# A change to a kernel

A Trainium2 kernel in raw Bass. Each change is traced through the code before it is run; then its result is given, and at the end why.

## The inputs

From the reference program:

~~~python
D_MODEL = 2048
BATCH = 1
SEQ = 512
DEPTH = 1
CTX_LEN = 256
GRID_W = 64
N_DIR = 2
D_MIX = D_MODEL
SSD_WIDTH = D_MIX // 2
GDN_WIDTH = D_MIX - SSD_WIDTH
SSD_HEAD_DIM = 64
SSD_HEADS = SSD_WIDTH // SSD_HEAD_DIM
SSD_GROUPS = 2
SSD_HEADS_PER_GROUP = SSD_HEADS // SSD_GROUPS
SSD_STATE = 128
SSD_CONV_DIM = SSD_WIDTH + 2 * SSD_GROUPS * SSD_STATE
GDN_HEAD_DIM = 128
GDN_HEADS = GDN_WIDTH // GDN_HEAD_DIM
GDN_CONV_DIM = 3 * GDN_WIDTH
CONV_K = 5
CHUNK = 128
EPS = 1e-6
OFF_XBC = D_MIX
OFF_DT = OFF_XBC + SSD_CONV_DIM
OFF_QKV = OFF_DT + N_DIR * SSD_HEADS
OFF_BETA = OFF_QKV + GDN_CONV_DIM
OFF_ALPHA = OFF_BETA + N_DIR * GDN_HEADS
IN_DIM = OFF_ALPHA + N_DIR * GDN_HEADS
DEPTH_2 = 2
PLE_DIM = 256
N_EVEN = (DEPTH_2 + 1) // 2
N_ODD = DEPTH_2 // 2
CHUNK_2 = 64
CONV_W = 4
A_DK = 128
A_WIDTH = D_MODEL // 2
A_HEADS = A_WIDTH // A_DK
A_DV = A_WIDTH // A_HEADS
A_QK = A_HEADS * A_DK
B_WIDTH = D_MODEL // 2
B_BLOCK = 128
B_BLOCKS = B_WIDTH // B_BLOCK
LRU_C = 8.0
def setup_inputs(seed=0):
    out = dict(first_inputs(seed))
    for name, value in second_inputs(seed + 1).items():
        if name != "x":
            out[name + "_2"] = value
    return out
def setup_inputs(seed=0):
    import zlib
    import numpy as np
    out = dict(_drawn_inputs(seed))
    spreads = {}
    factors = {'ctx': 3.457,
     'c_ctx': 4.806,
     'b_ada': 4.068,
     'post_norm_w': 3.183,
     'conv_ssd_b': 6.318,
     'ssd_d': 4.496,
     'ssd_norm_w': 3.596,
     'gdn_norm_w': 6.105,
     'e_norm_2': 4.794,
     'a_lb_logits_2': 8.0,
     'a_norm_2': 8.0,
     'b_conv_b_2': 3.45,
     'b_b_r_2': 8.0,
     'b_b_i_2': 5.551,
     'o_norm_2': 6.565,
     'c_conv_b_2': 200.0,
     'c_b_i_2': 64.0,
     'c_norm_2': 30.631,
     'ple_norm_2': 39.088,
     'final_norm_2': 20.534}
    for name, (base, spread) in spreads.items():
        noise = np.random.default_rng([zlib.crc32(name.encode()), seed]).standard_normal(out[name].shape)
        drawn = base * np.exp(spread * noise) if base else spread * noise
        out[name] = jnp.asarray(drawn.astype(out[name].dtype))
    for name, factor in factors.items():
        out[name] = (out[name] * factor).astype(out[name].dtype)
    return out
~~~

## The kernel

This version passes the check below. Parts that the changes do not touch are left out, as marked.

~~~python
from contextlib import ExitStack
import numpy as np
import concourse.bass as bass
from concourse import mybir
F32 = mybir.dt.float32
F32R = mybir.dt.float32r
ALU = mybir.AluOpType
ACT = mybir.ActivationFunctionType
AX = mybir.AxisListType
EXP_LN = "natural_log_exp_and_others"
P = 128
D = 2048
KD = D // P
LAT = 512
CTX = 256
TOK = CTX + LAT
GRID_W = 64
EPS = 1e-6
CHUNKS = TOK // P
# ... lines 20 to 25 left out
        before = nc.snapshot_sems()
# ... lines 27 to 30 left out
def stay_busy(pe, bank, tile, count):
    for _ in range(count):
        pe.matmul(bank[:, 0:P], tile[:], tile[:], start=True, stop=True)
class Sig:
    def __init__(self, sem, per=1, base=0):
        self.sem, self.per, self.base = sem, per, base
    def value(self, it, n):
        return it * self.per + (self.base + n)
# ... lines 39 to 78 left out
    ident, ones, neg = consts["ident"], consts["ones"], consts["neg"]
    with ExitStack() as ctx:
        def sb(name, *shape):
            return ctx.enter_context(nc.sbuf_tensor("gdn_" + name, [P, *shape], F32))
# ... lines 83 to 85 left out
        bank = [ctx.enter_context(nc.psum_tensor(f"gdn_bank{i}", [P, 512], F32)) for i in range(8)]
# ... lines 87 to 126 left out
        z_loaded, stored = sem("z_loaded"), sem("stored")
        squared, sums, norm_ln, inv_norm, normed = sem("squared"), sem("sums"), sem("norm_ln"), sem("inv_norm"), sem("normed")
# ... lines 129 to 866 left out
GW = HPG * SSD_P
# ... lines 868 to 874 left out
ROWS = [
    [("b_ada", 48), ("pre_norm_w", 16), ("post_norm_w", 16), ("conv_ssd_b", 12), ("ssd_norm_w", 8), ("gdn_norm_w", 1)],
    [("conv_ssd_w", 60), ("c_conv_w_2", 64)],
    [("conv_gdn_w", 120)],
    [("e_norm_2", 16), ("o_norm_2", 16), ("final_norm_2", 16), ("ple_norm_2", 32), ("a_norm_2", 8), ("c_norm_2", 16),
     ("b_conv_b_2", 8), ("b_b_r_2", 8), ("b_b_i_2", 8)],
# ... lines 881 to 895 left out
def columns(cols, name, lo=0, n=None):
    for t, tile in enumerate(ROWS):
        at = 0
        for key, rows in tile:
# ... lines 900 to 904 left out
def opening_stage(nc, a, consts, cols, vec, x, x_inv, c_act, c_pad, u, tok, rows, sq, sum_sq, w_small, w_parts, h_dram, kept, raw, w, lead):
    GROUP = 4
    WIDE = GROUP * P
    TILES = TOK // P
    RING, ROWS_IN = len(w), 4
# ... lines 910 to 914 left out
    with ExitStack() as ctx:
        def sb(name, *shape, dt=F32):
            return ctx.enter_context(nc.sbuf_tensor("mod_" + name, [P, *shape], dt))
        def sem(name):
            return nc.alloc_semaphore("mod_" + name)
        ident, ones = consts["ident"], consts["ones"]
# ... lines 921 to 928 left out
        acc = [ctx.enter_context(nc.psum_tensor(f"mod_acc{i}", [P, WIDE], F32)) for i in range(2)]
# ... lines 930 to 934 left out
        c_loaded, c_set, w_in = sem("c_loaded"), sem("c_set"), [sem(f"w_in{i}") for i in range(RING)]
# ... lines 936 to 939 left out
        normed, hi_set, lo_set = sem("normed"), sem("hi_set"), sem("lo_set")
# ... lines 941 to 1137 left out
        def _(dve):
# ... lines 1139 to 1233 left out
            for g in range(1, len(GROUPS) // 2):
                columns_of(2 * g + 1)
                low(range(GROUP * g, GROUP * (g + 1)))
                if g + 1 < len(GROUPS) // 2:
                    columns_of(2 * g + 2)
                    first(range(GROUP * (g + 1), GROUP * (g + 2)))
# ... lines 1240 to 1251 stand in the diff
        self.loads, self.sums = 0, 0
    def place(self, n):
        return n // (KD // self.ROWS), n % (KD // self.ROWS) * self.ROWS
    def load(self, sp, upto):
        while self.loads < min(upto, self.pieces):
            n = self.loads
            m, k0 = self.place(n)
            if n >= 2:
                sp.wait_ge(self.summed, self.ROWS * (n - 1))
            at = 2 * D + m * self.WIDE
            sp.dma_start(self.w[n % 2][:], self.w_v[:, k0:k0 + self.ROWS, at:at + self.WIDE]).then_inc(self.w_in[n % 2], 16)
            self.loads += 1
# ... lines 1264 to 1277 left out
    def columns_of(self, pe, bank):
        pe.wait_ge(self.summed, self.ROWS * self.pieces)
        for b in range(KD):
            last = pe.matmul(bank[:, b:b + 1], self.acc[:, b * P // self.WIDE, b * P % self.WIDE:b * P % self.WIDE + P],
                             self.consts["ones"][:, 0:1], start=True, stop=True)
        last.then_inc(self.ready, 1)
# ... lines 1284 to 1288 left out
class FirstWeights:
    def __init__(self, nc, chunks, lows):
        self.chunks, self.lows, self.tiles = chunks, lows, None
        self.w_in = [nc.alloc_semaphore(f"first_w_in{r}") for r in range(len(chunks))]
        self.hi_set, self.lo_set = nc.alloc_semaphore("first_w_hi_set"), nc.alloc_semaphore("first_w_lo_set")
    def load(self, sp, r):
        sp.dma_start(self.tiles[0][r][:], self.chunks[r]).then_inc(self.w_in[r], 16)
    def split_high(self, act):
        for r in range(len(self.chunks)):
            act.wait_ge(self.w_in[r], 16)
            act.activation(self.tiles[1][r][:], self.tiles[0][r][:], ACT.Copy).then_inc(self.hi_set, 1)
    def split_low(self, dve):
        dve.sem_inc(self.lo_set, len(self.chunks))
        for r in range(self.lows):
# ... lines 1303 to 1308 stand in the diff
        self.w, self.col0, self.blocks, self.kind, self.dst = w, col0, blocks, kind, dst
        self.func, self.taps, self.bias, self.extra = func, taps, bias, extra
        self.rounds = blocks // 4
# ... lines 1312 to 1319 stand in the diff
    KC = kd // C
    R = C
# ... lines 1322 to 1325 left out
    with ExitStack() as ctx:
        def sb(nm, *shape, dt=F32):
            return ctx.enter_context(nc.sbuf_tensor(f"{name}_{nm}", [P, *shape], dt))
        def sem(nm):
            return nc.alloc_semaphore(f"{name}_{nm}")
        tokens = lat0 + LAT
# ... lines 1332 to 1339 stand in the diff
        w_in, hi_s, lo_s = lead.w_in, lead.hi_set, lead.lo_set
        done_s, evac_s = sem("chunk_done"), sem("evacuated")
        tap_s, out_s = sem("taps"), sem("out_set")
        stored_s = [sem("stored0"), sem("stored1")]
# ... lines 1344 to 1346 left out
        plan, blocks_done, taps_done, outs_done, stores_done = [], 0, 0, 0, 0
# ... lines 1348 to 1384 left out
        def _(sp):
            def body(g, pl, it, final):
                w_v = g.w.rearrange("(k p) n -> p k n", p=P)
                for j in range(2 * C):
# ... lines 1389 to 1391 left out
                    sp.wait_ge(lo_s, pl["lo"].value(it, j + 1 - R))
                    sp.dma_start(w[j % R][:], w_v[:, c * KC:(c + 1) * KC, bass.ds(it * (2 * PAIR) + (g.col0 + q * PAIR), PAIR)]
                                 ).then_inc(w_in[j % R], 16)
                    if gate is not None and j == C:
                        if g is segments[0] and it == 0:
# ... lines 1397 to 1402 stand in the diff
                for j in range(2 * C):
                    q, c = j // C, j % C
# ... lines 1405 to 1410 stand in the diff
                    for kk in range(KC):
                        k = c * KC + kk
                        first, end = k == 0, k == kd - 1
# ... lines 1414 to 1421 left out
                        for i in range(2):
# ... lines 1423 to 1426 left out
                            if g.context[q]:
                                context = acc[q][i][1][:, 0:lat0]
                                pe.matmul(context, wh, c_hi[:, k, :], start=first, stop=False)
                                pe.matmul(context, wh, c_lo[:, k, :], start=False, stop=False)
                                pe.matmul(context, wl, c_hi[:, k, :], start=False, stop=end)
# ... lines 1432 to 1441 stand in the diff
                b, blk = s % 2, it * 4 + s
                if g.kind in ("conv5", "conv4"):
                    act.wait_ge(out_s, pl["out"].value(it, s + 1))
                elif g.kind in ("act", "sig2", "tok"):
                    act.wait_ge(evac_s, pl["evac"].value(it, s + 1))
# ... lines 1447 to 1459 left out
                else:
                    act.dma_start(g.dst[blk], out_b[b][:, 0, lat0:tokens]).then_inc(stored_s[b], 16)
            def body(g, pl, it, final):
                for q in range(2):
                    for c in range(C if not (final and q == 1) else 0):
                        j = (q + 1) * C + c
                        r = j % R
# ... lines 1467 to 1473 stand in the diff
                                act.activation(raw[b][:, 0:lat0], acc[q][b][1][:, 0:lat0], ACT.Copy)
                            act.activation(raw[b][:, lat0:tokens], acc[q][b][0][:, :], ACT.Copy).then_inc(evac_s, 1)
                    for b in range(2):
# ... lines 1477 to 1497 left out
                        elif g.kind == "keep":
                            act.activation(g.dst[:, bass.ds(blk, 1), :].rearrange("p o t -> p (o t)"), bank[:, :],
                                           ACT.Copy).then_inc(evac_s, 1)
                        elif g.kind == "gate":
                            act.wait_ge(out_s, pl["out"].value(it, s - 1) + 2)
# ... lines 1503 to 1510 stand in the diff
            dve.sem_inc(stored_s[0], 16)
            dve.sem_inc(stored_s[1], 16)
            if any(g.kind == "gate" for g in segments):
                dve.sem_inc(out_s, 2)
# ... lines 1515 to 1517 left out
            def taps(g, pl, it, s):
# ... lines 1519 to 1529 left out
                for j in (0, 1, 3, 4) if g.kind == "conv5" else (0, 1, 2):
# ... lines 1531 to 1546 left out
                    else:
                        dve.scalar_tensor_tensor(mixed[b][:, -off:LAT], raw[b][:, 0:LAT + off], weight(j),
                                                 mixed[b][:, -off:LAT], ALU.mult, ALU.add).then_inc(tap_s, 1)
                        n += 1
            def body(g, pl, it, final):
                for q in range(2):
                    for c in range(C if not (final and q == 1) else 0):
                        j = (q + 1) * C + c
# ... lines 1555 to 1560 stand in the diff
                        if g.kind in ("conv5", "conv4"):
                            taps(g, pl, it, s)
                            if gate is not None and s % 2 == 1:
                                gate.sum(dve, gate_pieces(g, it) - (1 if s == 1 else 0))
# ... lines 1565 to 1585 left out
        def _(pool):
            for c in range(C if x_in_dram else 0):
                if c >= 2:
                    pool.wait_ge(x_lo_set, c - 1)
# ... lines 1590 to 1595 stand in the diff
        self.kind, self.w, self.col, self.dst = kind, w, col, dst
        self.k_rows, self.kd = k_rows, kd
        self.acc, self.rows_set = acc, rows_set
        self.func, self.taps, self.bias, self.free, self.acc_free = func, taps, bias, free, acc_free
        self.width = {"tok": 2 * P, "wide": 4 * P}.get(kind, P)
        self.banks_free = banks_free
        self.finishes = kind in ("act", "conv4", "sig2")
        self.stores = stores
class Lead:
    def __init__(self, nc, name, chunks):
        self.chunks = chunks
        self.first, self.rest = range(len(chunks) - 1), range(len(chunks) - 1, len(chunks))
        self.w_in = [nc.alloc_semaphore(f"{name}_w_in{r}") for r in range(len(chunks))]
        self.hi_set, self.lo_set = nc.alloc_semaphore(f"{name}_hi_set"), nc.alloc_semaphore(f"{name}_lo_set")
    def place(self, slots, total):
        ring = len(slots[0])
        last = sorted((total - 1 - (total - 1 - r) % ring, r) for r in range(len(self.chunks)))
        self.last_use = [m for m, _ in last]
        self.w, self.w_hi, self.w_lo = ([tiles[r] for _, r in last] for tiles in slots)
    def load(self, sp, lo_set):
        for j, (w, k0, rows, col, width) in enumerate(self.chunks):
            sp.wait_ge(lo_set, self.last_use[j] + 1)
            sp.dma_start(self.w[j][:].rearrange("p (k n) -> p k n", k=rows),
                         w.rearrange("(k p) n -> p k n", p=P)[:, k0:k0 + rows, col:col + width]).then_inc(self.w_in[j], 16)
    def split_high(self, act, chunk_done, chunks):
        for j in chunks:
            act.wait_ge(self.w_in[j], 16)
            act.wait_ge(chunk_done, self.last_use[j] + 1)
            act.activation(self.w_hi[j][:], self.w[j][:], ACT.Copy).then_inc(self.hi_set, 1)
    def split_low(self, dve, chunks):
        for j in chunks:
            dve.wait_ge(self.hi_set, j + 1)
            dve.tensor_tensor(self.w_lo[j][:], self.w[j][:], self.w_hi[j][:].bitcast(F32), ALU.subtract).then_inc(self.lo_set, 1)
class Projection:
    CHUNK = 4 * P
    def __init__(self, nc, ctx, name, x, jobs, ring, inv, inv_col=None, acc=None, abreast=(), slots=None, lead=None, ahead=None):
        self.ahead = ahead or 2 * ring
        self.x_hi, self.x_lo = x
        self.jobs, self.ring, self.inv, self.inv_col = jobs, ring, inv, inv_col
        def sem(nm):
            return nc.alloc_semaphore(f"{name}_{nm}")
        def sb(nm, dt):
            return [ctx.enter_context(nc.sbuf_tensor(f"{name}_{nm}{r}", [P, self.CHUNK], dt)) for r in range(ring)]
        if lead is not None:
            slots = lead.w, lead.w_hi, lead.w_lo
        self.w, self.w_hi, self.w_lo = slots or (sb("w", F32), sb("w_hi", F32R), sb("w_lo", F32R))
        self.total = sum(job.kd for job in jobs)
        self.acc = acc or [[ctx.enter_context(nc.psum_tensor(f"{name}_acc{q}{i}", [P, 512], F32)) for i in range(2)] for q in range(2)]
        self.finish_no, self.store_no = [], []
        stored, finished = [0, 0], 0
# ... lines 1646 to 1662 left out
        self.chunks, self.chunk_of, self.job_end, self.chunk_end = [], {}, {}, {}
# ... lines 1664 to 1673 left out
            self.w_in, self.hi_set, self.lo_set = [sem(f"w_in{r}") for r in range(ring)], sem("hi_set"), sem("lo_set")
        self.x_set, self.evacuated, self.tapped = sem("x_set"), sem("evacuated"), sem("tapped")
        self.finished, self.stored = sem("finished"), [sem("stored0"), sem("stored1")]
# ... lines 1677 to 1705 left out
    def load_weights(self, sp, upto):
        while self.loads < min(upto, len(self.chunks)):
            m = self.loads
            job, k0, rows = self.chunks[m]
            if m >= self.ring:
                sp.wait_ge(self.lo_set, m - self.ring + 1)
            k0 = k0 if job.k_rows is None else job.k_rows[k0 // rows]
            src = job.w.rearrange("(k p) n -> p k n", p=P)[:, k0:k0 + rows, job.col:job.col + job.width]
            sp.dma_start(self.w[m % self.ring][:].rearrange("p (k n) -> p k n", k=rows), src
                         ).then_inc(self.w_in[m % self.ring], 16)
            self.loads += 1
# ... lines 1717 to 1790 left out
    def split_high(self, act, upto):
        while self.his < min(upto, len(self.chunks)):
            m = self.his
            act.wait_ge(self.w_in[m % self.ring], 16 * (m // self.ring + 1))
            if m >= self.ring:
                act.wait_ge(self.chunk_done, m - self.ring + 1)
            act.activation(self.w_hi[m % self.ring][:], self.w[m % self.ring][:], ACT.Copy).then_inc(self.hi_set, 1)
            self.his += 1
    def split_low(self, eng, upto):
        while self.los < min(upto, len(self.chunks)):
            m = self.los
            eng.wait_ge(self.hi_set, m + 1)
            eng.tensor_tensor(self.w_lo[m % self.ring][:], self.w[m % self.ring][:], self.w_hi[m % self.ring][:].bitcast(F32),
                              ALU.subtract).then_inc(self.lo_set, 1)
            self.los += 1
# ... lines 1806 to 1831 left out
        acc = self.accumulator(n)
# ... lines 1833 to 1875 left out
        self.a, self.raw, self.gdn_tabs, self.ssd_tabs, self.cum_rows, self.consts = a, raw, gdn_tabs, ssd_tabs, cum_rows, consts
        NS, NG = self.NS, self.NG = 2 * SSD_H, 2 * GDN_H
        N = self.N = NS + NG
        def sb(name, *shape):
            return ctx.enter_context(nc.sbuf_tensor("fg_" + name, [P, *shape], F32))
# ... lines 1881 to 1891 left out
        self.done = 0
    def load(self, sp):
        a, NS, N = self.a, self.NS, self.N
        for dst, ssd, gdn in ((self.bias, "ssd_dt_bias", "gdn_dt_bias"), (self.rate, "ssd_a_log", "gdn_a_log")):
            sp.dma_start(dst[:, 0:NS], a[ssd].rearrange("l d h -> l (d h)").to_broadcast([P, NS])).then_inc(self.loaded, 16)
            sp.dma_start(dst[:, NS:N], a[gdn].rearrange("l d h -> l (d h)").to_broadcast([P, self.NG])).then_inc(self.loaded, 16)
# ... lines 1898 to 1908 left out
        NS, NG, N, raw, x, soft, log_a, beta = self.NS, self.NG, self.N, self.raw, self.x, self.soft, self.log_a, self.beta
# ... lines 1910 to 1971 left out
class SsdSlots:
    LAST = 20
    def __init__(self, total):
        order, self.before = [], {}
        def put(item, steps):
            order.append(item)
# ... lines 1978 to 1985 stand in the diff
            for i in range(ADDS):
                put(("add", g, i), 4)
# ... lines 1988 to 2000 left out
            self.at[item] = passed
# ... lines 2002 to 2009 stand in the diff
    ident, ones, neg = consts["ident"], consts["ones"], consts["neg"]
    with ExitStack() as ctx:
        def sb(name, *shape):
            return ctx.enter_context(nc.sbuf_tensor("ssd_" + name, [P, *shape], F32))
        def sem(name):
            return nc.alloc_semaphore("ssd_" + name)
# ... lines 2016 to 2021 left out
        bank = [ctx.enter_context(nc.psum_tensor(f"ssd_bank{i}", [P, 512], F32)) for i in range(8)]
# ... lines 2023 to 2025 left out
            halves = early.enter_context(nc.sbuf_tensor("ssd_halves", [P, SSD_G, LC, 2, 2, HPG], F32))
# ... lines 2027 to 2030 left out
        stored, z_stored = sem("stored"), sem("z_stored")
        jobs = []
        for g in range(SSD_G):
            for b in range(GB):
# ... lines 2035 to 2041 stand in the diff
        xw_set, add_ready, h_decayed, h_set, xdt_set = sem("xw_set"), sem("add_ready"), sem("h_decayed"), sem("h_set"), sem("xdt_set")
# ... lines 2043 to 2045 left out
        sums, inv_ln, inv_set, normed = sem("sums"), sem("inv_ln"), sem("inv_set"), sem("normed")
        z_set, z_out_set = sem("z_set"), sem("z_out_set")
        hi_set, halves_set, halves_turned, split_set = sem("hi_set"), sem("halves_set"), sem("halves_turned"), sem("split_set")
# ... lines 2049 to 2056 left out
        def _(sp):
            def load(g):
                if g > 0:
                    sp.wait_ge(y_gated, LC * g)
                sp.dma_start(x_in[:], xbcT[g * GB:(g + 1) * GB].rearrange("b p t -> p b t")).then_inc(loaded, 16)
                sp.dma_start(b_in[:], xbcT[g + 8]).then_inc(loaded, 16)
                sp.dma_start(c_in[:], xbcT[g + 10, :, CTX:TOK]).then_inc(loaded, 16)
            def store(g):
                for b in range(GB):
                    sp.wait_ge(normed, GB * g + b + 1)
                    sp.dma_start(yT[g * GB + b], y[:, b, :]).then_inc(stored, 16)
            def store_z(g, blocks=range(GB)):
                for b in blocks:
                    sp.wait_ge(z_out_set, GB * g + b + 1)
                    sp.dma_start(zT[SSD_H // 2 + g * GB + b], z_out[:, b, :]).then_inc(z_stored, 16)
# ... lines 2072 to 2081 stand in the diff
            proj.sp_upto(sp, slots.at[("y", 0, 2 * LC - 1)])
            load(1)
# ... lines 2084 to 2098 left out
        def _(pe):
            def expo_sums(g, n):
                N = MASKS * g + n
# ... lines 2102 to 2112 left out
            def outputs(g, pr):
# ... lines 2114 to 2121 left out
                for r in range(4 * half, 4 * half + 4):
                    out = bank[2 + c % 2][(r % 2) * SSD_P:(r % 2 + 1) * SSD_P, (r // 2) * P:(r // 2 + 1) * P]
                    cols = slice(r * SSD_P, (r + 1) * SSD_P)
                    for d in range(2):
                        j = ORDER[d].index(c + CTX_CHUNKS)
                        at = (2 * pr + d) % 4
# ... lines 2128 to 2134 stand in the diff
            gates.pe_rows(pe)
            pe.wait_ge(halves_set, 2 * SSD_G)
# ... lines 2137 to 2195 left out
        def _(act):
            def silu_out(g, blocks=range(GB)):
# ... lines 2198 to 2207 stand in the diff
            for g in range(SSD_G):
                for r in range(TURNS):
# ... lines 2210 to 2226 left out
                def growth(n):
                    N = MASKS * g + n
# ... lines 2229 to 2259 left out
        def _(pool):
            pool.wait_ge(gates.dve_n, 15)
            for g in range(SSD_G):
# ... lines 2263 to 2279 left out
                for n in range(MASKS):
# ... lines 2281 to 2286 left out
                    if n == 0 and g > 0:
                        pool.wait_ge(sums, g)
                    pool.tensor_tensor(c_grow[:, n % 4, :, :], grow[:, n % 2, :, :], c_in[:, c * P:(c + 1) * P].unsqueeze(1)
                                       .to_broadcast([P, 4, P]), ALU.mult).then_inc(cgrow_set, 1)
# ... lines 2291 to 2300 stand in the diff
            cum = tabs[:, 3, CTX_CHUNKS:CHUNKS]
            dve.tensor_copy(cum_hi[:], cum).then_inc(hi_set, 1)
# ... lines 2303 to 2308 stand in the diff
                dve.tensor_tensor(halves[:, g, :, 1], cum[:, :, :, hs], cum_hi[:, :, :, hs].bitcast(F32), ALU.subtract).then_inc(halves_set, 1)
            dve.wait_ge(skip_in, 16)
# ... lines 2311 to 2379 left out
    def __init__(self, nc, name, ones, h, sum_sq, gain, proj, inv, eps, bank):
        self.ones, self.h, self.sum_sq, self.gain, self.proj, self.inv, self.eps, self.bank = ones, h, sum_sq, gain, proj, inv, eps, bank
        def sem(nm):
            return nc.alloc_semaphore(f"{name}_{nm}")
        self.hi_set, self.eps_set = sem("u_hi_set"), sem("eps_set")
        self.sums_ready, self.ln_set, self.inv_set = sem("sums_ready"), sem("ln_set"), sem("inv_set")
    def act(self, act):
        proj = self.proj
# ... lines 2388 to 2396 left out
        proj = self.proj
# ... lines 2398 to 2415 left out
        self.ones, self.h, self.h_dram, self.y_dram, self.post_gain, self.gain = ones, h, h_dram, y_dram, post_gain, gain
        self.proj, self.lead, self.y_ring, self.mixed, self.sq, self.total = proj, lead, y_ring, mixed, sq, total
        self.inv, self.eps, self.bank = inv, eps, bank
# ... lines 2419 to 2430 left out
        proj = self.proj
# ... lines 2432 to 2455 left out
        proj = self.proj
# ... lines 2457 to 2472 left out
        proj.act_jobs = self.lead
# ... lines 2474 to 2493 left out
        proj = self.proj
# ... lines 2495 to 2518 left out
        proj.dve_jobs = self.lead
# ... lines 2520 to 2596 left out
    ident, ones, scan_masks, start = consts["ident"], consts["ones"], consts["scan"], consts["start"]
    w = a["e_w_in_2"].rearrange("l k n -> (l k) n")
    gain, norm_w, lower = columns(cols, "e_norm_2"), columns(cols, "a_norm_2"), vec["lower"]
# ... lines 2600 to 2602 left out
    plan = EvenSlots()
    with ExitStack() as ctx:
        def sb(name, *shape, dt=F32):
            return ctx.enter_context(nc.sbuf_tensor("ev_" + name, [P, *shape], dt))
# ... lines 2607 to 2622 left out
        raw, mixed = ([sb(f"{nm}{b}", LAT) for b in range(2)] for nm in ("raw", "mixed"))
# ... lines 2624 to 2635 left out
        jobs = []
# ... lines 2637 to 2658 left out
        proj = Projection(nc, ctx, "ev", (u_hi, u_lo), jobs, 8, inv, inv_col, acc=[second[0:2], second[2:4]],
                          abreast=(plan.LEAD, plan.LEAD + 1, plan.LEAD + 2), slots=slots)
        following.place(slots, len(proj.chunks))
        tail.place()
        proj.raw, proj.mixed = raw, mixed
# ... lines 2664 to 2680 left out
        stored, l_stored = sem("stored"), sem("l_stored")
# ... lines 2682 to 3064 left out
    ident, ones, neg, start, last_row = (consts[n] for n in ("ident", "ones", "neg", "start", "last"))
    w = a["o_w_in_2"].rearrange("l k n -> (l k) n")
    gain, norm_w = columns(cols, "o_norm_2"), columns(cols, "c_norm_2")
# ... lines 3068 to 3074 left out
        def sb(name, *shape, dt=F32, owner=ctx):
            return owner.enter_context(nc.sbuf_tensor("od_" + name, [P, *shape], dt))
# ... lines 3077 to 3084 left out
        tabs = sb("tabs", ML_TABS, ML_CH, ML_H)
# ... lines 3086 to 3145 left out
            def load(hd):
                b = hd % 2
                sp.dma_start(k_in[b][:], qk_dram[hd + ML_H]).then_inc(loaded[b], 16)
                sp.dma_start(q_in[b][:], qk_dram[hd]).then_inc(loaded[b], 16)
                sp.dma_start(v_tok[b][:], v_view[:, :, ML_E * P * hd:ML_E * P * (hd + 1)]).then_inc(loaded[b], 16)
# ... lines 3151 to 3412 left out
    def __init__(self, kind, at, w, col):
        self.kind, self.at, self.w, self.col = kind, at, w, col
        self.kd, self.width = (2, 2 * P) if kind == "embed" else (KD, P)
        self.chunks = self.kd * self.width // Projection.CHUNK
# ... lines 3417 to 3434 left out
        def sb(name, *shape, dt=F32):
            return owner.enter_context(nc.sbuf_tensor(f"ta{i}_{name}", [P, *shape], dt))
# ... lines 3437 to 3471 left out
    def load_weights(self, sp, lo, hi):
        for m in range(lo, min(hi, len(self.chunk_job))):
            job = self.jobs[self.chunk_job[m]]
            rows = Projection.CHUNK // job.width
            k0 = (m - self.first_chunk[self.chunk_job[m]]) * rows
            if m >= self.RING:
                sp.wait_ge(self.lo_set, m - self.RING + 1)
            sp.dma_start(self.w[m % self.RING][:].rearrange("p (k n) -> p k n", k=rows),
                         job.w.rearrange("(k p) n -> p k n", p=P)[:, k0:k0 + rows, job.col:job.col + job.width]
                         ).then_inc(self.w_in[m % self.RING], 16)
# ... lines 3482 to 3588 left out
        def split_high(upto):
            while done[0] < min(upto, len(self.chunk_job)):
                m = done[0]
                act.wait_ge(self.w_in[m % RING], 16 * (m // RING + 1))
                if m >= RING:
                    act.wait_ge(chunk_done, m - RING + 1)
                act.activation(self.w_hi[m % RING][:], self.w[m % RING][:], ACT.Copy).then_inc(self.hi_set, 1)
                done[0] += 1
# ... lines 3597 to 3683 left out
        def split_low(upto):
            while done[0] < min(upto, len(self.chunk_job)):
                m = done[0]
                dve.wait_ge(self.hi_set, m + 1)
                dve.tensor_tensor(self.w_lo[m % RING][:], self.w[m % RING][:], self.w_hi[m % RING][:].bitcast(F32), ALU.subtract
                                  ).then_inc(self.lo_set, 1)
                done[0] += 1
# ... lines 3691 to 3745 left out
def kernel_program(nc, a, out):
# ... lines 3747 to 3752 left out
    with ExitStack() as ctx:
        def sb(name, *shape):
            return ctx.enter_context(nc.sbuf_tensor(name, [P, *shape], F32))
# ... lines 3756 to 3763 left out
        def split_pair(owner, name, *shape):
            return [owner.enter_context(nc.sbuf_tensor(f"{name}_{part}", [P, *shape], F32R)) for part in ("hi", "lo")]
# ... lines 3766 to 3769 left out
        def overlay(name, *shape):
            return laid.enter_context(nc.sbuf_tensor(name, [P, *shape], F32))
        with ExitStack() as first:
            for key in FIRST_CONSTS:
                consts[key] = first.enter_context(nc.sbuf_tensor("k_" + key, [P, *CONSTS[key]], F32))
            gdn_tabs = first.enter_context(nc.sbuf_tensor("gdn_tabs", [P, GDN_TABS, CHUNKS, 2, GDN_H], F32))
            with ExitStack() as laid:
                c_pad = overlay("c_pad", KD, B32)
            ssd_tabs = first.enter_context(nc.sbuf_tensor("ssd_tabs", [P, SSD_TABS, CHUNKS, 2, SSD_H], F32))
            with ExitStack() as laid:
# ... lines 3780 to 3785 stand in the diff
                        return owner.enter_context(nc.sbuf_tensor(f"{name}_{part}", [P, KD, n], F32R))
                    with nc.sbuf_tensor("x1", [P, KD, LAT], F32, side="right") as x_lat, \
                            nc.sbuf_tensor("x1_inv", [P, TOK], F32, side="right") as x_inv:
                        c_act = gates.enter_context(nc.sbuf_tensor("c_act", [P, KD, 2], F32))
# ... lines 3790 to 3807 left out
                        pieces = pieces[3:] + pieces[:3]
                        first_w = FirstWeights(nc, [w_in.rearrange("(k p) n -> p k n", p=P)[:, 4 * r:4 * r + 4, OFF_QKV:OFF_QKV + 2 * P]
                                                    for r in range(4)], 2)
                        with ExitStack() as laid:
                            first_w.tiles = [[laid.enter_context(nc.sbuf_tensor(f"p1_{nm}{r}", [P, 4, 2 * P], dt)) for r in range(4)]
                                             for nm, dt in (("w", F32), ("w_hi", F32R), ("w_lo", F32R))]
                        laid_w = inner.enter_context(nc.sbuf_tensor("p1_space", [P, 5 * 16 * P], F32))
                        kept = nc.alloc_semaphore("x_kept")
# ... lines 3816 to 3836 stand in the diff
                      a["w_out"].rearrange("l k n -> (l k) n"), y1[0:MIX], mix_part, kq_tile)
        for key in LATE_CONSTS:
            consts[key] = sb("k_" + key, *CONSTS[key])
        h = sb("h", KD, LAT)
        p_tok, p_in = sb("p_tok", LAT // P, 2 * P), nc.alloc_semaphore("p_in")
        slots = [[ctx.enter_context(nc.sbuf_tensor(f"{nm}{r}", [P, Projection.CHUNK], dt)) for r in range(6)]
# ... lines 3843 to 3853 left out
        def first_tail(owner):
            owner.enter_context(nc.sbuf_tensor("sum_sq_pad", [P, LAT], F32))
# ... lines 3856 to 3888 left out
~~~

## The check

Each version is built for the chip and then run in the instruction-level simulator with its race detector on. The run must end, and the outputs must be finite and agree with the reference within bounds. A version can fail by a data race, a semaphore race, a deadlock, NaN or inf, wrong values, a read of memory that it has not written, or a refusal by the build. The simulator fills memory that was never written with NaN and refuses most reads of bytes that still belong to an earlier tile.

## Change 1, to the kernel above

~~~diff
--- before.py
+++ after.py
@@ -1240,12 +1240,12 @@
             lead.split_low(dve)
 class GateStream:
     ROWS, WIDE = 4, 512
-    def __init__(self, nc, ctx, a, consts, cols, c_act, post_gain):
+    def __init__(self, nc, ctx, a, consts, cols, c_act, post_gain, w):
         self.consts, self.cols, self.c_act, self.post_gain = consts, cols, c_act, post_gain
         self.w_v = a["w_ada"].rearrange("l (p k) n -> (l p) k n", k=KD)
         self.groups = D // self.WIDE
         self.pieces = self.groups * KD // self.ROWS
-        self.w = [ctx.enter_context(nc.sbuf_tensor(f"gate_w{i}", [P, self.ROWS, self.WIDE], F32)) for i in range(2)]
+        self.w = w
         self.acc = ctx.enter_context(nc.sbuf_tensor("gate_acc", [P, self.groups, self.WIDE], F32))
         self.w_in = [nc.alloc_semaphore(f"gate_w_in{i}") for i in range(2)]
         self.summed, self.ready, self.biased = (nc.alloc_semaphore("gate_" + n) for n in ("summed", "ready", "biased"))
@@ -1303,6 +1303,26 @@
             dve.wait_ge(self.hi_set, r + 1)
             dve.tensor_tensor(self.tiles[2][r][:], self.tiles[0][r][:], self.tiles[1][r][:].bitcast(F32), ALU.subtract
                               ).then_inc(self.lo_set, 1)
+class ZLead:
+    RING = 4
+    def __init__(self, nc, owner, w):
+        self.source = w.rearrange("(k p) n -> p k n", p=P)
+        self.chunks = list(range(self.RING))
+        self.w, self.w_hi, self.w_lo = ([owner.enter_context(nc.sbuf_tensor(f"z_{nm}{r}", [P, Projection.CHUNK], dt, side="right"))
+                                         for r in self.chunks] for nm, dt in (("w", F32), ("w_hi", F32R), ("w_lo", F32R)))
+        self.w_in = [nc.alloc_semaphore(f"z_w_in{r}") for r in self.chunks]
+        self.hi_set, self.lo_set = nc.alloc_semaphore("z_hi_set"), nc.alloc_semaphore("z_lo_set")
+    def load(self, sp):
+        for r in self.chunks:
+            sp.dma_start(self.w[r][:].rearrange("p (k n) -> p k n", k=4), self.source[:, 4 * r:4 * r + 4, 0:P]).then_inc(self.w_in[r], 16)
+    def split_high(self, act):
+        for r in self.chunks:
+            act.wait_ge(self.w_in[r], 16)
+            act.activation(self.w_hi[r][:], self.w[r][:], ACT.Copy).then_inc(self.hi_set, 1)
+    def split_low(self, dve):
+        for r in self.chunks:
+            dve.wait_ge(self.hi_set, r + 1)
+            dve.tensor_tensor(self.w_lo[r][:], self.w[r][:], self.w_hi[r][:].bitcast(F32), ALU.subtract).then_inc(self.lo_set, 1)
 class Segment:
     def __init__(self, w, col0, blocks, kind, dst, func=None, taps=None, bias=None, extra=None, context=(True, True)):
         self.context = context if kind == "conv5" else (False, False)
@@ -1312,8 +1332,8 @@
         main = {"conv4": 4, "gate": 2}.get(kind, 0)
         per_block = [(9 if self.context[s // 2] else 5) if kind == "conv5" else main for s in range(4)]
         self.taps_before = [sum(per_block[:s]) for s in range(5)]
-@stage
-def project_stage(nc, name, x, segments, lat0=0, kd=KD, x_from=None, reload=None, context=None, gate=None, lead=None, kept=None):
+def project_stage(nc, name, x, segments, lat0=0, kd=KD, x_from=None, reload=None, context=None, gate=None, lead=None, kept=None,
+                  conv_tiles=None, following=None):
     has_ctx = lat0 > 0
     has_conv = any(s.kind in ("conv5", "conv4") for s in segments)
     C = min(4, kd)
@@ -1332,8 +1352,7 @@
         w, w_hi, w_lo = lead.tiles
         early = lead.lows
         out_b = [sb(f"out{b}", 2 if any(s.kind == "sig2" for s in segments) else 1, tokens) for b in range(2)]
-        raw = [sb(f"raw{b}", tokens) for b in range(2)] if has_conv else None
-        mixed = [sb(f"mixed{b}", tokens) for b in range(2)] if has_conv else None
+        raw, mixed = conv_tiles
         banks = 2 if has_ctx or any(s.kind == "tok" for s in segments) else 1
         acc = [[[ctx.enter_context(nc.psum_tensor(f"{name}_acc{q}{i}{r}", [P, 512], F32)) for r in range(banks)]
                 for i in range(2)] for q in range(2)]
@@ -1397,6 +1416,8 @@
                             sp.wait_ge(kept, 16)
                         gate.load(sp, gate_pieces(g, it))
             rounds(sp, body)
+            sp.wait_ge(gate.summed, gate.ROWS * gate.pieces)
+            following.load(sp)
         @block.tensor
         def _(pe):
             def body(g, pl, it, final):
@@ -1405,6 +1426,9 @@
                     if c == 0:
                         pe.wait_ge(evac_s, pl["evac"].value(it, 2 * q - 2))
                     pe.wait_ge(lo_s, pl["lo"].value(it, j + 1))
+                    if final and q == 1 and c == C - 1:
+                        pe.wait_ge(evac_s, plan[-1]["evac"].value(segments[-1].rounds - 1, 2))
+                        gate.columns_of(pe, acc[0][0][1])
                     if x_from is not None and g is segments[0] and q == 0:
                         pe.wait_ge(x_lo_set, c + 1)
                     hi, lo = w_hi[j % R], w_lo[j % R]
@@ -1432,10 +1456,6 @@
                             last = pe.matmul(lat, wl, x_hi[:, k, :], start=False, stop=end)
                     last.then_inc(done_s, 1)
             rounds(pe, body)
-            if gate is not None:
-                pe.wait_ge(evac_s, plan[-1]["evac"].value(segments[-1].rounds - 1, 2))
-                gate.columns_of(pe, acc[0][0][1])
-                stay_busy(pe, acc[0][1][1], gate.consts["ones"], 27)
         @block.scalar
         def _(act):
             def store(g, pl, it, s):
@@ -1467,7 +1487,11 @@
                         act.wait_ge(w_in[r], pl["loads"][r].value(it, 16 * (j // R + 1)))
                         act.wait_ge(done_s, pl["done"].value(it, j + 1 - R))
                         act.activation(w_hi[r][:], w[r][:], ACT.Copy).then_inc(hi_s, 1)
+                    if final and q == 1:
+                        following.split_high(act)
                     act.wait_ge(done_s, pl["done"].value(it, (q + 1) * C))
+                    if g is segments[0] and it == 0 and q == 0:
+                        act.wait_ge(kept, 16)
                     if g.kind in ("conv5", "conv4"):
                         for b in range(2):
                             if g.context[q]:
@@ -1503,8 +1527,6 @@
                             act.activation(out_b[b][:, 0, :], bank[:, :], ACT.Sigmoid).then_inc(evac_s, 1)
                         store(g, pl, it, s)
             rounds(act, body)
-            for b in range(2):
-                act.wait_ge(stored_s[b], stores_done + 16)
         @block.vector
         def _(dve):
             dve.sem_inc(evac_s, 4)
@@ -1555,6 +1577,8 @@
                         r = j % R
                         dve.wait_ge(hi_s, pl["hi"].value(it, j + 1))
                         dve.tensor_tensor(w_lo[r][:], w[r][:], w_hi[r][:].bitcast(F32), ALU.subtract).then_inc(lo_s, 1)
+                    if final and q == 1:
+                        following.split_low(dve)
                     for b in range(2):
                         s = 2 * q + b
                         here = bass.ds(it * 4 + s, 1)
@@ -1590,6 +1614,8 @@
                 pool.dma_start(x_ring[:, c % 2], x_from[c * KC:(c + 1) * KC].rearrange("b p t -> p b t")).then_inc(x_in[c % 2], 16)
             if reload is not None:
                 pool.dma_start(reload[0][:], reload[1].rearrange("b p t -> p b t")).then_inc(reloaded, 16)
+        return dict(done=(done_s, blocks_done // 2 * C), evacuated=(evac_s, blocks_done + 4),
+                    stored=[(stored_s[b], stores_done + 16) for b in range(2)])
 class Job:
     def __init__(self, kind, w, col, dst=None, func=None, taps=None, bias=None, free=None, stores=False, acc_free=None,
                  acc=None, rows_set=None, k_rows=None, kd=KD, banks_free=()):
@@ -1978,8 +2004,8 @@
             self.before[item] = steps
         for g in range(SSD_G):
             if g == 0:
-                put("sums", 10)
-                put("rows", 14)
+                put("sums", 16)
+                put("rows", 12)
             put(("first", g), 4 if g == 0 else 8)
             for r in range(TURNS):
                 put(("turn", g, r), 2 - g)
@@ -2002,8 +2028,7 @@
 TURNS = CHUNKS + 2
 ADDS = 2 * (CHUNKS - 1)
 MASKS = 4 * LC
-@stage
-def ssd_stage(nc, a, consts, u, w_z, raw, cum_split, gdn_tabs, tabs, cum_rows, xbcT, norm_w, zT, yT, kq_tile, kq, kq_in, qkvT):
+def ssd_stage(nc, a, consts, u, w_z, raw, cum_split, gdn_tabs, tabs, cum_rows, xbcT, norm_w, zT, yT, kq_tile, kq, kq_in, qkvT, made, lead):
     ORDER = [list(range(CHUNKS)), [1, 0, 5, 4, 3, 2]]
     EXPO_BANK = [0, 1, 5, 6]
     RING = 4
@@ -2035,7 +2060,9 @@
                 jobs.append(Job("plain", w_z, (g * GB + b) * P, y[:, b, :], free=(stored, 16 * GB * g) if g else None))
             for b in range(GB):
                 jobs.append(Job("plain", w_z, (SSD_H // 2 + g * GB + b) * P, z_out[:, b, :], free=(z_stored, 16 * GB * g) if g else None))
-        proj = Projection(nc, ctx, "z", u, jobs, RING, None, acc=[[bank[4]], [bank[7]]])
+        jobs[1].acc_free = made["evacuated"]
+        proj = Projection(nc, ctx, "z", u, jobs, RING, None, acc=[[bank[7]], [bank[4]]], lead=lead)
+        proj.x_waited = KD
         slots = SsdSlots(KD * len(jobs))
         loaded, skip_in, skip_set, consts_set = sem("loaded"), sem("skip_in"), sem("skip_set"), sem("consts_set")
         turned, copied, cb_ready, cb_set = sem("turned"), sem("copied"), sem("cb_ready"), sem("cb_set")
@@ -2072,10 +2099,12 @@
             def load_kq(hd):
                 sp.dma_start(kq[hd][:, 0:LAT], qkvT[hd, :, CTX:TOK]).then_inc(kq_in[hd], 16)
                 sp.dma_start(kq[hd][:, LAT:LAT + TOK], qkvT[hd + GDN_H]).then_inc(kq_in[hd], 16)
-            proj.load_weights(sp, 2)
+            proj.load_weights(sp, 2 * RING)
+            sp.wait_ge(*made["done"])
             gates.load(sp)
-            proj.load_weights(sp, RING)
             sp.dma_start(row[:], a["ssd_d"].to_broadcast([P, SSD_H])).then_inc(skip_in, 16)
+            for b in range(2):
+                sp.wait_ge(*made["stored"][b])
             load(0)
             proj.sp_upto(sp, slots.at["rows"])
             gates.store(sp)
@@ -2128,7 +2157,6 @@
                         pe.matmul(out, x_dt[:, c % 2, d, cols], dec[:, at, r % 4, :], start=(d == 0), stop=False)
                         last = pe.matmul(out, h_state[:, d, slot(j - 1), cols], c_grow[:, at, r % 4, :], start=False, stop=(d == 1))
                 last.then_inc(y_mms, 1)
-            stay_busy(pe, bank[0], ones, 14)
             proj.pe_upto(pe, slots.at["sums"])
             gates.pe_sums(pe)
             proj.pe_upto(pe, slots.at["rows"])
@@ -2198,10 +2226,10 @@
                 for b in blocks:
                     act.wait_ge(proj.evacuated, 2 * GB * g + GB + b + 1)
                     act.activation(z_out[:, b, :], z_out[:, b, :], ACT.Silu).then_inc(z_out_set, 1)
+            proj.split_high(act, RING + 1)
             act.preload_act_table_set(EXP_LN)
-            proj.split_high(act, 2)
             gates.act_logs(act)
-            proj.split_high(act, RING)
+            proj.split_high(act, RING + 3)
             gates.act_tables(act)
             proj.act_upto(act, slots.at["rows"])
             act.wait_ge(consts_set, 1)
@@ -2291,10 +2319,9 @@
         @block.vector
         def _(dve):
             dve.memset(eps[:], EPS).then_inc(consts_set, 1)
-            dve.sem_inc(proj.x_set, KD)
-            proj.split_low(dve, 2)
+            proj.split_low(dve, RING + 1)
             gates.dve_logs(dve)
-            proj.split_low(dve, RING)
+            proj.split_low(dve, RING + 3)
             gates.dve_tables(dve)
             proj.dve_upto(dve, slots.at["sums"])
             dve.tensor_scalar(ncum[:], tabs[:, 3], -1.0, None, ALU.mult).then_inc(skip_set, 1)
@@ -2303,6 +2330,8 @@
             turns = ident[:].rearrange("p (c l n) -> p c l n", c=LC, l=2)
             dve.tensor_tensor(pick[:].rearrange("p c d r -> p c (d r)"), turns[:, :, 0, :], turns[:, :, 1, :], ALU.add).then_inc(hi_set, 1)
             dve.wait_ge(hi_set, 2)
+            for b in range(2):
+                dve.wait_ge(*made["stored"][b])
             for g in range(SSD_G):
                 hs = slice(g * HPG, (g + 1) * HPG)
                 dve.tensor_copy(halves[:, g, :, 0], cum_hi[:, :, :, hs].bitcast(F32)).then_inc(halves_set, 1)
@@ -3780,6 +3809,7 @@
                 cum_split = [laid.enter_context(nc.sbuf_tensor("ssd_cum_split", [P, SSD_G, P], F32R)),
                              laid.enter_context(nc.sbuf_tensor("ssd_pick", [P, LC, 2, HPG], F32R))]
             with ExitStack() as gates:
+                z_space = first.enter_context(ExitStack())
                 raw_gates = gates.enter_context(nc.sbuf_tensor("raw_gates", [P, CHUNKS, GATES], F32))
                 with ExitStack() as inner:
                     def half(owner, name, part, n):
@@ -3816,21 +3846,33 @@
                         opening_stage(nc, a, consts, cols, vec, (x_ctx, x_lat), x_inv, c_act, c_pad, (u_ctx, u), tok, rows, sq, sum_sq, w_small,
                                       [w_in[:, OFF_DT:OFF_QKV], w_in[:, OFF_BETA:OFF_BETA + 4 * GDN_H]], h_dram, kept, raw_gates, pieces, first_w)
                     inner.enter_context(nc.sbuf_tensor("p1_space_lo", [P, 8 * 2 * P], F32))
+                    with ExitStack() as laid:
+                        conv_tiles = [[laid.enter_context(nc.sbuf_tensor(f"p1_{nm}{b}", [P, TOK], F32, side="right")) for b in range(2)]
+                                      for nm in ("raw", "mixed")]
+                    kq_tile = first.enter_context(nc.sbuf_tensor("kq", [P, CHUNKS * GW], F32, side="right"))
+                    kq = [kq_tile[:, n * (LAT + TOK):min((n + 1) * (LAT + TOK), CHUNKS * GW)] for n in range(3)]
+                    kq_in = [nc.alloc_semaphore(f"kq_in{i}") for i in range(2)]
+                    with ExitStack() as laid:
+                        gate_w = [laid.enter_context(nc.sbuf_tensor(f"gate_w{b}", [P, GateStream.ROWS, GateStream.WIDE], F32, side="right"))
+                                  for b in range(2)]
+                    joined = nc.snapshot_sems()
+                    z_lead = ZLead(nc, z_space, w_in)
                     gdn_taps, ssd_taps = columns(cols, "conv_gdn_w"), columns(cols, "conv_ssd_w")
                     ssd_bias = columns(cols, "conv_ssd_b")
-                    project_stage(nc, "p1", u, [
+                    made = project_stage(nc, "p1", u, [
                         Segment(w_in, OFF_QKV, GDN_H, "conv5", qkv, ACT.Silu, gdn_taps, None, QKV_BLOCKS, (False, False)),
                         Segment(w_in, OFF_QKV + GDN_H * P, 2 * GDN_H, "conv5", qkv[GDN_H:], ACT.Silu, gdn_taps[:, GDN_H:], None,
                                 QKV_BLOCKS),
                         Segment(w_in, OFF_XBC, 8, "conv5", xbc, ACT.Silu, ssd_taps, ssd_bias, XBC_BLOCKS),
                         Segment(w_in, OFF_XBC + 8 * P, 4, "conv5", xbc[8:], ACT.Silu, ssd_taps[:, 8:], ssd_bias[:, 8:], XBC_BLOCKS,
                                 (True, False)),
-                    ], lat0=CTX, context=u_ctx, gate=(a, consts, cols, c_act, vec["post_gain"]), lead=first_w, kept=kept)
-                kq_tile = first.enter_context(nc.sbuf_tensor("kq", [P, CHUNKS * GW], F32, side="right"))
-                kq = [kq_tile[:, n * (LAT + TOK):min((n + 1) * (LAT + TOK), CHUNKS * GW)] for n in range(3)]
-                kq_in = [nc.alloc_semaphore(f"kq_in{i}") for i in range(2)]
+                    ], lat0=CTX, context=u_ctx, gate=(a, consts, cols, c_act, vec["post_gain"], gate_w), lead=first_w, kept=kept, conv_tiles=conv_tiles,
+                        following=z_lead)
                 ssd_stage(nc, a, consts, u, w_in, raw_gates, cum_split, gdn_tabs, ssd_tabs, cum_rows, xbc, columns(cols, "ssd_norm_w"), z1, y1[0:8],
-                          kq_tile, kq, kq_in, qkv)
+                          kq_tile, kq, kq_in, qkv, made, z_lead)
+                z_space.close()
+                nc.clear_and_free_semaphores(nc.allocated_since(joined))
+                nc.all_engine_barrier()
             mix_part = scratch("mix_part", KD, P, LAT)
             gdn_stage(nc, consts, kq, kq_in, qkv, gdn_tabs, cum_rows, columns(cols, "gdn_norm_w"), z1[8:16], y1[8:16],
                       scratch("blocks_in", 2, 2, 2, CHUNKS, 4, B32, B32), scratch("blocks_out", 2, 2, 2, 2, CHUNKS, 4, B32, B32),
~~~

### Trace

1. Hunks in order.
 - GateStream takes `w` instead of allocating it.
 - ZLead is new: 4 slots each of w, w_hi and w_lo on the right side, with semaphores z_w_in, z_hi_set and z_lo_set.
 - `@stage` leaves project_stage; raw and mixed come in as `conv_tiles`.
 - SP ends by waiting gate.summed, then loads ZLead.
 - PE runs gate.columns_of before the last chunk, and stay_busy goes.
 - ACT gains following.split_high and a wait on kept, and loses its closing stored waits.
 - DVE gains following.split_low. The stage returns done, evacuated and stored targets.
 - Slots become sums 16, rows 12. ssd_stage loses `@stage`, swaps acc to bank 7 then 4, takes the lead, and changes its load and split counts.
 - Stored waits come on SP and DVE; stay_busy and the x_set increment go.
 - The caller overlays conv_tiles with kq and gate_w with z tiles, then clears semaphores once.

2. Right-side layout. conv_tiles are 4 × 768 × 4 = 12288 B. kq is 6 × 512 × 4 = 12288 B, so it covers exactly those tiles. gate_w is 2 × 4 × 512 × 4 = 16384 B. The z tiles are 12 × 2048 = 24576 B: the 8 of w and w_hi cover gate_w, and w_lo lies beyond. z_space closes before kq, so the order of release is last in, first out. The full SBUF total cannot be formed, since u and other tiles are left out.

3. Do raw writes hit the old x_lat while its store still reads it? ACT waits `kept, 16` in segment 0, it 0, q 0, before the first raw copy. DVE writes mixed from raw, after that copy. SP already waits kept before gate_w is loaded. These accesses are ordered.

4. Can z loads overwrite gate_w too early? There are 4 × 16 / 4 = 16 pieces, and SP waits `gate.summed` ≥ 64 before `following.load(sp)`. The DVE sums read gate_w before incrementing. ACT writes z_w_hi only after z_w_in, hence after the sums, and DVE writes z_w_lo after z_hi_set. Closed by the SP wait.

5. Does the final round cycle? Rounds number 2 + 4 + 2 + 1 = 9. In the last, ACT at q=1 waits for the z loads, which need all 64 sums. If piece 16 were summed only at s=3 of that round, DVE would need ACT's later evacuation and a cycle would close. The body of gate_pieces is left out. The printed call subtracts 1 at s=1 and not at s=3, matching two pieces per round. At 2(round+1), 16 is reached in round index 7. At 2·round+1, the s=1 sum in round index 8 asks for 16, still before q=1. Nothing printed shows a later schedule.

6. PE in that round, q=1, c=3 waits for two evacuations of the last round, then for 64 sums. ACT's q=0 evacuations need only done_s of q=0, already issued. columns_of writes acc[0][0][1], bank 1, whose context was copied by those evacuations. The last chunk uses banks 4 and 6. No open accumulation is cleared there.

7. `done` is 36 // 2 × 4 = 72, and PE increments 9 × 2 × 4 = 72 times, the last after columns_of. So the SP wait on done also covers gate_acc and the w tiles. The evacuated target is 36 + 4 = 40, matching the initial increment of 4. stored_s targets are those of the removed ACT waits.

8. Are the stores lost from sight? SP waits both before load(0), so xbc and qkv are in DRAM before being read. DVE waits both before halves. By the Trainium skill's DMA page only the full count means landed; these are full counts. Other ssd tiles written before those waits (eps, ncum, the gate tables, y) could lie on out_b. The declarations deciding left-side addresses are partly left out. Before out_b stand u_ctx and 48 KiB of p1 space, so tiles early in the ssd stack fall on w space, whose readers end with done_s.

9. Is DVE's first ssd write ordered against PE? DVE's final taps need raw for s=3, which ACT copied after done_s reached 72. ACT likewise passed that wait. Both engines are then past all PE reads of w and u_ctx.

10. PSUM at the handover. acc is allocated in the order q, i, r, so acc[1][1][1] is bank 7. The last segment has context (True, False), so bank 7 is last read in round 7, and PE at q=1, c=0 of round 8 waits for all prior evacuations. Job 0 may therefore use bank 7 at once. Job 1 uses bank 4 with acc_free = evacuated 40. Gate sums in other banks need gate logs that ACT produces after its evacuations; the Trainium skill's PSUM page gives ACT a strict FIFO.

11. The z chunks. Job 0 has kd 16, width 128 and column 0, hence 4 chunks of 4 rows; ZLead loads rows 4r..4r+3, columns 0:128, the same data. Projection's lead branch at 1664 to 1673 is left out. With counters at 4, chunk 4 waits lo_set ≥ 1, and chunk 7 waits ≥ 4, supplied by ZLead. ACT for m=4 waits w_in[0] ≥ 32 and chunk_done ≥ 1; PE runs job 0 with lo_set 1..4 and no x wait.

12. Then PE goes to step 16, all of job 0, and pe_sums. ACT's split to 7 needs chunk_done 3, which precedes pe_sums. PE to rows, 16 + 12 = 28, needs chunks 4..6, so lo_set 7, which is what DVE's `RING + 3` gives. The early counts agree and form no cycle.

13. Semaphores. `joined` is taken after kq_in and before z_lead, so kq_in survives into gdn while the p1, gate, z and ssd ones are cleared together. x_set loses its increment, and `x_waited = KD` removes its wait. stay_busy results in either stage are read nowhere printed. The weight splits stay F32 to F32R in SBUF on ACT and DVE, legal as before.

14. The riskiest new access is ZLead over gate_w together with the early ACT wait in the last round; the summed ≥ 64 wait closes the data side, and the piece count the cycle. Left-side overlap with out_b is the residual doubt, as a possible race. No printed line leads to a fault, so the forecast is a pass.

Verdict before the run: it passes the check (chance of passing: 72 in 100).

### Result

The version passed the check. It also gave the right result on a Trainium2 chip.

## Why change 1 passed

A near version failed with a data race:

~~~text
RaceCondition: Single-core race (core 0)
WRITE(ssd_halves) without proper synchronization with prior op READ(p1_out0) that updates p1_stored0 to 304, but this WRITE only waited on p1_stored0 >= 288 since its last clear or decrement (96 increments before that are not counted). The prior op is SDMA packets on HWDGE queue of Activation (qActDynamicHW) engines 0,1,2,3,4,5,6,7,8,9,10,11,12,13,14,15 (#40 on engine 0).
[cut]
~~~

From that version to this one:

~~~diff
--- before.py
+++ after.py
@@ -2331,4 +2331,6 @@
             dve.tensor_tensor(pick[:].rearrange("p c d r -> p c (d r)"), turns[:, :, 0, :], turns[:, :, 1, :], ALU.add).then_inc(hi_set, 1)
             dve.wait_ge(hi_set, 2)
+            for b in range(2):
+                dve.wait_ge(*made["stored"][b])
             for g in range(SSD_G):
                 hs = slice(g * HPG, (g + 1) * HPG)
~~~

The change drops `@stage` and ACT's closing `act.wait_ge(stored_s[b], stores_done + 16)`. The projection's last stores out of `out_b` may therefore still be in flight when ssd code starts, and ssd tiles reuse that SBUF.

By the printed code each parity stores 18 of the 36 blocks. With the initial `dve.sem_inc(stored_s[0], 16)` the full count is 18 × 16 + 16 = 304, which is the target the stage returns.

The easiest break is DVE's write of `halves`. The near version lacks `dve.wait_ge(*made["stored"][b])` in front of it. Its message names that write against the ACT-queue store reading `p1_out0`, which raises `p1_stored0` to 304, while DVE was ordered only to 288, one store short. The passing version waits for both full targets there. SP makes the same two waits before `load(0)`, but a wait on SP's queue by itself orders nothing on DVE's.

The deciding rule is that reused bytes must be ordered after the old DMA read. It comes from the message. The Trainium skill's DMA page supplies the other half: only the full completion count shows that a DMA has finished on all its engines.

The trace in hindsight. The forecast was right. Step 8 decided it: it put DVE's stored waits before `halves` and noted that these are full counts. It did not work out 304 or say how far DVE would be ordered without the wait. Recounted, 9 rounds, done 72, evacuated 40, summed 64 and the chunk counts 4 to 7 agree with the code. Step 5 guesses `gate_pieces`; steps 8, 9 and 10 lean on left-out placement and gate code, and step 11 on the lead branch. For the checker, the pass settles the cycle doubt of step 5 and step 8's doubt about other tiles over `out_b`. The reported chip run gave the right result, which does not by itself prove ordering.

To carry over. When a stage's closing waits are removed so that the next stage overlaps it, check that each engine's first write onto the bytes that the last store reads is ordered after the full count of that store; a wait on another engine's queue does not by itself cover it.
